# A change to a kernel

A Trainium2 kernel in raw Bass for eight cores. Each change is traced through the code before it is run; then its result is given, and at the end why.

## The inputs

From the reference program:

~~~python
D_MODEL = 1024
BATCH = 8
SEQ = 2048
DEPTH = 4
DEC_BATCH = 128
DEC_SEQ = 4
PAST_LEN = 16384
PAGE_SIZE = 128
W_A = D_MODEL
N_BLK_A = 8
BLK_A = W_A // N_BLK_A
W_B = D_MODEL
CONV_A = 4
CONV_B = 3
LRU_C = 8.0
ALPHA = (2.0 * DEPTH) ** 0.25
BETA = (8.0 * DEPTH) ** -0.25
LN_EPS = 1e-6
N_IN = 2 * W_A + 4 * W_B + 2 * D_MODEL
SPLITS = (W_A, 2 * W_A, 2 * W_A + W_B, 2 * W_A + 2 * W_B, 2 * W_A + 3 * W_B,
          2 * W_A + 4 * W_B, 2 * W_A + 4 * W_B + D_MODEL)
kernel_name = "hybrid_rglru_shortconv_adaln_deepnorm_step"
def setup_inputs(seed: int = 0) -> dict:
    key = jax.random.key(seed)
    ks = jax.random.split(key, 24)
    nrm = jax.random.normal
    f32 = jnp.float32
    a0 = jax.random.uniform(ks[12], (DEPTH, W_A), f32, 0.9, 0.999)
    return {
        "x_prompt": nrm(ks[0], (BATCH, SEQ, D_MODEL), f32),
        "x_sample": nrm(ks[1], (DEC_BATCH, DEC_SEQ, D_MODEL), f32),
        "state_rglru_h": 0.5 * nrm(ks[2], (DEPTH, DEC_BATCH, W_A), f32),
        "state_rglru_conv": nrm(ks[3], (DEPTH, DEC_BATCH, CONV_A - 1, W_A), f32),
        "state_sconv": 0.5 * nrm(ks[4], (DEPTH, DEC_BATCH, CONV_B - 1, W_B), f32),
        "c_prompt": nrm(ks[5], (BATCH, D_MODEL), f32),
        "c_sample": nrm(ks[6], (DEC_BATCH, D_MODEL), f32),
        "w_c": 0.5 * D_MODEL ** -0.5 * nrm(ks[7], (DEPTH, D_MODEL, 3 * D_MODEL), f32),
        "b_c": 0.01 * nrm(ks[8], (DEPTH, 3 * D_MODEL), f32),
        "w_in": D_MODEL ** -0.5 * nrm(ks[9], (DEPTH, D_MODEL, N_IN), f32),
        "conv_a_w": CONV_A ** -0.5 * nrm(ks[10], (DEPTH, CONV_A, W_A), f32),
        "conv_a_b": 0.01 * nrm(ks[11], (DEPTH, W_A), f32),
        "w_r": BLK_A ** -0.5 * nrm(ks[13], (DEPTH, N_BLK_A, BLK_A, BLK_A), f32),
        "b_r": 0.01 * nrm(ks[14], (DEPTH, W_A), f32),
        "w_i": BLK_A ** -0.5 * nrm(ks[15], (DEPTH, N_BLK_A, BLK_A, BLK_A), f32),
        "b_i": 0.01 * nrm(ks[16], (DEPTH, W_A), f32),
        "lru_lambda": jnp.log(a0) - jnp.log1p(-a0),
        "conv_b_w": CONV_B ** -0.5 * nrm(ks[17], (DEPTH, CONV_B, W_B), f32),
        "w_a_out": BETA * W_A ** -0.5 * nrm(ks[18], (DEPTH, W_A, D_MODEL), f32),
        "w_b_out": BETA * W_B ** -0.5 * nrm(ks[19], (DEPTH, W_B, D_MODEL), f32),
        "w_o": BETA * D_MODEL ** -0.5 * nrm(ks[20], (DEPTH, D_MODEL, D_MODEL), f32),
        "ln_g": 1.0 + 0.05 * nrm(ks[21], (DEPTH, D_MODEL), f32),
        "ln_b": 0.01 * nrm(ks[22], (DEPTH, D_MODEL), f32),
    }
~~~

## The kernel

This version passes the check below. Parts that the changes do not touch are left out, as marked.

~~~python
import contextlib
import numpy as np
import concourse.bass as bass
import concourse.mybir as mybir
from concourse.bass_utils import run_bass_kernel_spmd
F32 = mybir.dt.float32
BF16 = mybir.dt.bfloat16
AF = mybir.ActivationFunctionType
ALU = mybir.AluOpType
D = 1024
NCH = 8
DEPTH = 4
NCORES = 8
SEQ = 2048
NSB = 16
ST = 4
ALPHA = (2.0 * DEPTH) ** 0.25
LN_EPS = 1e-6
UNITS_PER_LAYER = 45
TW = 1088
NWB = 6
DMA_US = 3.3
class Buf:
    __slots__ = ("name", "w", "rs", "const", "solo")
    def __init__(self, name, solo=False):
        self.name = name
        self.solo = solo
        self.w = None
        self.rs = []
        self.const = False
class Op:
    __slots__ = ("eng", "fn", "deps", "sem", "val", "inc", "cost", "lat", "tbl", "idx", "start", "finish", "dma", "lock", "xfer")
ENGS = ("pe", "act", "dve", "pool", "sp")
SYNC_LAT = 0.08
TBL_SWITCH = 1.3
WINDOW = 100
PRIO_Q = 0.4
HOLD = 8
class Prog:
    def __init__(self, nc, stack):
        self.nc = nc
        self.stack = stack
        self.q = {e: [] for e in ENGS}
        self.esem = {e: stack.enter_context(nc.semaphore("sem_" + e)) for e in ENGS}
        self.dsem = {}
        self.dcnt = {}
        self.finals = []
        self.nops = 0
    def add(self, eng, fn, reads=(), writes=(), dma=None, cost=0.3, lat=0.0, tbl=0, lock=False, xfer=0.0):
        deps = []
        for b in reads:
            if b.w is not None:
                deps.append(b.w)
            if b.solo:
                deps.extend(r for r in b.rs if r.eng != eng)
        for b in writes:
            if b.w is not None:
                deps.append(b.w)
            deps.extend(b.rs)
        op = Op()
        op.eng = eng
        op.fn = fn
        op.cost = cost
        op.lat = lat
        op.tbl = tbl
        op.idx = self.nops
        self.nops += 1
        op.dma = dma
        op.lock = lock
        op.xfer = xfer
        op.start = None
        op.finish = None
        if dma is None:
            op.sem = self.esem[eng]
            op.val = None
            op.inc = 1
        else:
            if dma not in self.dsem:
                self.dsem[dma] = self.stack.enter_context(self.nc.semaphore("dsem_" + dma))
                self.dcnt[dma] = 0
            self.dcnt[dma] += 16
            op.sem = self.dsem[dma]
            op.val = self.dcnt[dma]
            op.inc = 16
        seen = set()
        dl = []
        for d in deps:
            if id(d) not in seen and d is not op:
                seen.add(id(d))
                dl.append(d)
        op.deps = dl
        for b in reads:
            if not b.const:
                b.rs.append(op)
        for b in writes:
            b.w = op
            b.rs = []
        self.q[eng].append(op)
        return op
# ... lines 100 to 209 left out
            def _(e):
                run("pe", e)
            @block.scalar
            def _(e):
                run("act", e)
            @block.vector
            def _(e):
                run("dve", e)
            @block.gpsimd
            def _(e):
                run("pool", e)
            @block.sync
            def _(e):
                run("sp", e)
def bc_last(ap, n):
    return bass.AP(ap.tensor, ap.offset, [list(x) for x in ap.ap] + [[0, n]])
def build_program():
    nc = bass.Bass("TRN2", target_bir_lowering=False, dynamic_dma_scratch_size=8192)
    with contextlib.ExitStack() as stack:
        _build(nc, stack)
    return nc
def _build(nc, stack):
    P = Prog(nc, stack)
    def dram(name, shape, kind):
        return nc.dram_tensor(name, shape, F32, kind=kind).ap()
# ... lines 235 to 246 left out
    def sb(name, shape, dt=F32):
        return stack.enter_context(nc.sbuf_tensor(name, shape, dt))
    def grid(name):
        return [[Buf(f"{name}{c}_{n}") for n in range(3)] for c in range(NCH)]
    X = sb("X", [128, NCH, TW])
    HN = sb("HN", [128, NCH, SEQ + 64], BF16)
    YA = sb("YA", [128, NCH, TW], BF16)
    YB = sb("YB", [128, NCH, TW], BF16)
    MG = sb("MG", [128, NCH, 576], BF16)
    XB, YAB, YBB, MGB = grid("X"), grid("YA"), grid("YB"), grid("MG")
    HNB = [[Buf(f"HN{c}_{n}") for n in range(5)] for c in range(NCH)]
    WB = [sb(f"WB{i}", [128, 2048], BF16) for i in range(NWB)]
    WBB = [Buf(f"WB{i}") for i in range(NWB)]
    WG = sb("WG", [128, 2048], BF16)
    WGB = Buf("WG")
    PRM = sb("PRM", [128, NCH, 64])
    PRMB = Buf("PRM")
    SST = sb("SST", [128, NCH, 96])
    SSTB = [Buf(f"SST{c}") for c in range(NCH)]
    PST = sb("PST", [128, DEPTH, NCH, 6])
    PSTB = [[Buf(f"PST{l}_{c}") for c in range(NCH)] for l in range(DEPTH)]
    MOD = sb("MOD", [128, 2, 24, 17])
    MODB = [[Buf(f"MOD{l}_{u}") for u in range(12)] for l in range(2)]
    SCTb = sb("SCTb", [128, NCH, 17], BF16)
    SCTB = Buf("SCT")
    SH = sb("SH", [128, DEPTH, NCH])
    S1 = sb("S1", [128, DEPTH, NCH])
    HBR = sb("HBR", [128, DEPTH, NCH])
    HBI = sb("HBI", [128, DEPTH, NCH])
    DERB = Buf("DER")
    IDN = sb("IDN", [128, 128])
    IDNB = Buf("IDN")
    ONES = sb("ONES", [128, 128])
    ONESB = Buf("ONES")
    class Ring:
        def __init__(self, name, n, w, dt=F32):
            t = sb(name, [128, n * w], dt)
            self.t = t
            self.ap = [t[:, i * w:(i + 1) * w] for i in range(n)]
            self.b = [Buf(f"{name}{i}") for i in range(n)]
            self.n = n
            self.k = 0
        def next(self):
            i = self.k
            self.k = (i + 1) % self.n
            return self.ap[i], self.b[i]
    RP = {}
    for nm, n in (("AX", 2), ("TZ", 2), ("BX", 2), ("TBZ", 2), ("XA", 2), ("TR", 2), ("TI", 2), ("A", 2), ("CB", 1),
                  ("TAB", 3)):
        wide = 516 if nm in ("AX", "CB") else 512
        narrow = {"AX": 112, "CB": 96, "TAB": 128}.get(nm, 64)
        RP[nm, "p"] = Ring("P" + nm, n, wide)
        RP[nm, "s"] = Ring("S" + nm, 1 if nm == "TAB" else n, narrow)
    RP["XAb", "p"] = Ring("PXAb", 2, 512, BF16)
    RP["XAb", "s"] = Ring("SXAb", 2, 64, BF16)
    RP["R", "p"] = Ring("PR", 1, 512)
    RP["R", "s"] = Ring("SR", 1, 64)
    RP["G", "s"] = Ring("SG", 2, 64)
    LT = sb("LT", [128, 4 * 512])
    LTA = [LT[:, i * 512:(i + 1) * 512] for i in range(4)]
    LTB = [Buf(f"LT{i}") for i in range(4)]
    lt = {"k": 0, "io": 0}
    def next_lt():
        k = lt["k"]
        lt["k"] = (k + 1) % 4
        return LTA[k], LTB[k]
    def next_io():
        k = lt["io"]
        lt["io"] = 1 - k
        return k, LT[:, k * 1024:(k + 1) * 1024], LTB[2 * k:2 * k + 2]
    STA = sb("STA", [128, 4, 12])
    MV = sb("MV", [128, 4, 2])
    RS = sb("RS", [128, 4, 2])
    STB = [Buf(f"ST{i}") for i in range(2)]
    LNR = sb("LNR", [128, 2, 512])
    LNRB = [Buf(f"LNR{i}") for i in range(2)]
    SQF = sb("SQF", [128, 2, 512])
    SQFB = [Buf(f"SQF{i}") for i in range(2)]
    F32R = mybir.dt.float32r
    AXX = mybir.AxisListType.X
    PS = [stack.enter_context(nc.psum_tensor(f"PS{i}", [128, 1024], F32)) for i in range(4)]
    BANKB = [Buf(f"BANK{i}", True) for i in range(8)]
    psn = {p.name for p in PS}
    def bank(i):
        return PS[i // 2][:, (i % 2) * 512:(i % 2) * 512 + 512]
    state = {"n": 0}
    used = [0, 1, 2, 3]
    held = [0, 0, 0, 0]
    def next_pair(hold=0):
        state["n"] += 1
        n = state["n"]
        k = min((i for i in range(4) if held[i] <= n), key=lambda i: used[i])
        used[k] = n + 4
        held[k] = n + hold
        return k
    def parts(t):
        r = [(t % 2, (t % 2) * 512, 512, "p")]
        if t == 1:
            r.append((2, 1024, 64, "s"))
        return r
    def home(t, kind):
        return (t, t * 512) if kind == "p" else (4, SEQ)
    def spread(base, extra):
        out = []
        for i, x in enumerate(base):
            out += x
            out += extra.get(i, [])
        return out
    NST = 4 * DEPTH
    cast = {}
    for l in range(1, DEPTH):
# ... lines 358 to 362 left out
        for u, w in zip(us, where):
            cast.setdefault(w, []).append(("W", u))
    def step(ex, j, *atoms):
        ex[j] = ex.get(j, []) + list(atoms)
    plan = [("IN",), ("H", 0, 0), ("H", 0, 1)]
    plan += [("M", 0, u) for u in (0, 4, 1, 5, 2, 6, 3, 7)]
    plan += [("HE", 0, 0), ("HE", 0, 1), ("RX",)]
    for s in range(NST + 1):
        a, la = s % 4, s // 4
        b, lb = (s - 1) % 4, (s - 1) // 4
        y, ly = (s - 2) % 4, (s - 2) // 4
        ex = {}
# ... lines 375 to 378 left out
        if s == 0:
            step(ex, 4, ("XS",), ("LN0",))
            pass
        if s == 1:
            for i in range(4):
                step(ex, i + 1, ("M", 0, 8 + i))
        l = la + 1
        if l < DEPTH:
            eight = [("M", l, u) for u in (0, 4, 1, 5, 2, 6, 3, 7)]
# ... lines 388 to 393 left out
            for i, m in enumerate(per.get(a, [])):
                step(ex, i * 5 // 8 if s == 2 else 2 * i + 1, m)
        if s >= 2:
            if ly < DEPTH - 1:
                step(ex, -1, ("LA", y, ly))
                step(ex, 5 if s == 2 else 3, ("LB", y, ly))
            elif y < 2:
                step(ex, -1, ("LN", y, ly))
                step(ex, 5, ("Y", y))
            elif s == NST:
                step(ex, 0, ("E", 2, 0))
                step(ex, 2, ("E", 2, 1))
        if s > 2 and lb == 0:
            step(ex, 6, ("X", b))
        elif s > 2:
            for c in range(NCH):
                step(ex, c, ("XL", b, c))
        if a == 0 and la < DEPTH:
            step(ex, 6, ("SL", la))
        if a == 2:
            step(ex, 6, ("SO", la))
        if a == 0 and s > 0:
            step(ex, 4, ("PO", la - 1))
        if a == 0 and la < DEPTH:
            plan += [("G", a, la)]
        plan += ex.get(-1, [])
        for j in range(NCH):
            if s < NST:
                plan += [("A", a, la, j)]
            if s > 0:
                plan += [("BA", b, lb, j), ("BB", b, lb, j)]
            plan += cast.get((s, j), [])
            plan += ex.get(j, [])
        if s > 0:
            plan += [("P3", b, lb, jj) for jj in range(4)]
    plan += [("E", 3, 0), ("E", 3, 1)]
    xsc_d = nc.dram_tensor("xsc", [4, 128, NCH * 512], F32, kind="Internal").ap()
    XSCB = [[Buf(f"XSC{i}_{c}") for c in range(NCH)] for i in range(4)]
    scr_d = nc.dram_tensor("scr", [DEPTH * UNITS_PER_LAYER, 128, 2048], BF16, kind="Internal").ap()
    SCRB = [Buf(f"SCR{i}") for i in range(DEPTH * UNITS_PER_LAYER)]
    def units_of(at):
        k = at[0]
        if k == "M":
            return [(None, at[1] * 12 + at[2])]
        if k == "A":
            return [(at[1], at[2] * UNITS_PER_LAYER + 1 + 3 * at[3] + i) for i in range(3)]
        if k in ("BA", "BB"):
            return [(at[1], at[2] * UNITS_PER_LAYER + 25 + 2 * at[3] + (k == "BB"))]
        if k == "P3":
            return [(at[1], at[2] * UNITS_PER_LAYER + 41 + at[3])]
        return []
    def load_unit(dst, dstB, key, t, u, reads=()):
        plain = t is not None and (t > 0 or u >= UNITS_PER_LAYER) and u % UNITS_PER_LAYER > 0
        if not plain:
            srcd = wc_d[u] if t is None else wmain_d[u]
            P.add("pool", lambda e: e.dma_start(out=dst[:, :], in_=srcd), reads=reads, writes=[dstB],
                  dma=f"wb{key}", cost=0.6, lat=2.2, xfer=DMA_US)
            if t == 0 and u % UNITS_PER_LAYER > 0:
                P.add("sp", lambda e: e.dma_start(out=scr_d[u], in_=dst[:, :]), reads=[dstB], writes=[SCRB[u]],
                      dma=f"ws{key}", cost=0.4, lat=2.2, xfer=1.56)
        else:
            P.add("sp", lambda e: e.dma_start(out=dst[:, :], in_=scr_d[u]), reads=[SCRB[u]], writes=[dstB],
                  dma=f"wh{key}", cost=0.4, lat=2.2, xfer=1.56)
    casts = []
    def cast_unit(u, after):
        k = len(casts)
        rd = [after] + ([SCRB[casts[k - 8]]] if k >= 8 else [])
        P.add("pool", lambda e: e.dma_start(out=scr_d[u], in_=wmain_d[u]), reads=rd, writes=[SCRB[u]],
              dma=f"pc{k % 8}", cost=0.6, lat=2.2, xfer=DMA_US)
        casts.append(u)
    lastx = {}
    def put_x(t, c):
        n, c0 = t % 2, (t % 2) * 512
        P.add("sp", lambda e: e.dma_start(out=xsc_d[t][:, c * 512:(c + 1) * 512], in_=X[:, c, c0:c0 + 512]),
              reads=[XB[c][n]] + ([XSCB[lastx[c]][c]] if c in lastx else []), writes=[XSCB[t][c]], dma=f"xp{c}",
              cost=0.2, lat=2.2, xfer=0.8)
        lastx[c] = t
    def get_x(t, c):
        n, c0 = t % 2, (t % 2) * 512
        P.add("sp", lambda e: e.dma_start(out=X[:, c, c0:c0 + 512], in_=xsc_d[t][:, c * 512:(c + 1) * 512]),
              reads=[XSCB[t][c]], writes=[XB[c][n]], dma=f"xg{c}", cost=0.2, lat=4.0, xfer=0.8)
    seq = [u for at in plan for u in units_of(at)]
    ws = {"load": 0, "get": 0, "free": 0}
    def ws_pump():
        while ws["load"] < len(seq) and ws["load"] < ws["free"] + NWB:
            j = ws["load"]
            slot = j % NWB
            load_unit(WB[slot], WBB[slot], slot, *seq[j])
            ws["load"] += 1
    def ws_get():
        ws_pump()
        i = ws["get"]
        assert i < ws["load"]
        ws["get"] += 1
        return WB[i % NWB], WBB[i % NWB]
    def ws_release(n=1):
        ws["free"] += n
        ws_pump()
    def fs(ap):
        return ap.free_size()
    def in_ps(ap):
        return ap.tensor.name in psn
    TBL = {AF.Tanh: 1, AF.Exp: 1, AF.Sqrt: 2, AF.Ln: 3}
    def act(out, in_, func, reads, writes, bias=None, scale=None):
        kw = {}
        nap = 0
        if bias is not None:
            kw["bias"] = bias
            nap += 0 if isinstance(bias, float) else 1
        if scale is not None:
            kw["scale"] = scale
            nap += 0 if isinstance(scale, float) else 1
        cost = (0.05 if in_ps(in_) else 0.093) + 0.093 * nap + fs(out) * 0.000833
        return P.add("act", lambda e: e.activation(out=out, in_=in_, func=func, **kw), reads, writes,
                     cost=cost, lat=0.17, tbl=TBL.get(func, 0))
    def ew(eng, fn, out, ins, reads, writes, ptr=False, rate=0.00104):
        n = fs(out)
        sbuf_ins = sum(1 for a in ins if not in_ps(a))
        if eng == "pool":
            cost, lock = 0.1 + n * (0.00217 if len(ins) > 1 else 0.0009), True
        else:
            fast = len(ins) == 1 and sbuf_ins == 1 and rate < 0.001
            cost = 0.068 + n * rate + (0.06 if ptr else 0.0)
            lock = (len(ins) > 1 and sbuf_ins > 1) or fast
        return P.add(eng, fn, reads, writes, cost=cost, lat=0.16, lock=lock)
    def tt(eng, out, in0, in1, op, reads, writes):
        return ew(eng, lambda e: e.tensor_tensor(out=out, in0=in0, in1=in1, op=op), out, [in0, in1], reads, writes)
    def ts(eng, out, in0, s1, op0, reads, writes):
        return ew(eng, lambda e: e.tensor_scalar(out=out, in0=in0, scalar1=s1, scalar2=None, op0=op0), out, [in0],
                  reads, writes, rate=0.00052)
    def stt(out, in0, scalar, in1, op0, op1, reads, writes):
        return ew("dve", lambda e: e.scalar_tensor_tensor(out=out, in0=in0, scalar=scalar, in1=in1, op0=op0, op1=op1),
                  out, [in0, in1], reads, writes, ptr=not isinstance(scalar, float))
    def cp(eng, out, in_, reads, writes):
        if eng == "act":
            return act(out, in_, AF.Copy, reads, writes)
        return ew(eng, lambda e: e.tensor_copy(out=out, in_=in_), out, [in_], reads, writes,
                  rate=0.00104 if in_ps(in_) else 0.00052)
    def mm_group(out, pairs, reads, writes, per=None):
        def fn(e):
            ins = None
            n = len(pairs)
            for i, (l_, r_) in enumerate(pairs):
                ins = e.matmul(out, l_, r_, start=(i == 0), stop=(i == n - 1))
            return ins
        if per is None:
            per = max(0.0285, 0.0025 + fs(out) / 2400.0)
        return P.add("pe", fn, reads, writes, cost=per * len(pairs), lat=0.25)
    def transpose(out, in_, ident, reads, writes):
        return P.add("pe", lambda e: e.transpose(out, in_, ident), reads, writes, cost=0.16, lat=0.25)
    def v4(ap):
        return ap.rearrange("p (c b t) -> p c b t", b=NSB, t=ST)
    def bc_mid(ap, k):
        a = [list(x) for x in ap.ap]
        return bass.AP(ap.tensor, ap.offset, [a[0], [0, k]] + a[1:])
    def v3(ap, inner):
        return ap.rearrange("p (b t) -> p b t", t=inner)
    def rows_T(src_ap, nrows, eng="sp", lat=2.2):
        k, io, iob = next_io()
        P.add(eng, lambda e: e.dma_start(out=io[:nrows, :], in_=src_ap), writes=iob, dma=f"io{k}{eng}", cost=0.1, lat=lat,
              xfer=1.6)
        pr = next_pair()
# ... lines 556 to 560 left out
    def evict_T(pst, bb, nrows, dst, dstb):
        for h in range(2):
            view = pst[:, h * 512:(h + 1) * 512].rearrange("p (c r) -> p c r", r=128)[:, :, 0:nrows]
            cp("act" if h else "dve", dst(4 * h), view, [bb[h]], dstb(4 * h))
    def load_rows(src, r, o, n):
        pst, bb = rows_T(src, r, lat=8.0)
        evict_T(pst, bb, r, lambda c: X[:, c:c + 4, o:o + r], lambda c: [XB[cc][n] for cc in range(c, c + 4)])
    def load_x(t):
        for tb in range(4):
            r0 = t * 512 + tb * 128
            load_rows(xp_d[r0:r0 + 128, :], 128, (t % 2) * 512 + tb * 128, t % 2)
    def load_xs():
        load_rows(xs_d[:, :], 64, 1024, 2)
    def flat(sl):
        return sl.rearrange("p a b -> p (a b)")
    def stats(srcs, h, i, srcB):
        k = 2 * h + i
        for q in range(2):
            P.add("dve", lambda e, q=q: e.bn_stats(out=STA[:, k, 6 * q:6 * q + 6], in_=srcs[q]), [srcB[q]], [STB[h]],
                  cost=0.6, lat=0.16)
        P.add("dve", lambda e: e.bn_aggr(out=MV[:, k, :], in_=STA[:, k, :]), [STB[h]], [STB[h]], cost=0.12, lat=0.16)
    def rstd(h, eps):
        k = 2 * h
        act(RS[:, k:k + 2, 0:1], MV[:, k:k + 2, 1:2], AF.Sqrt, [STB[h]], [STB[h]], bias=float(eps))
        P.add("dve", lambda e: e.reciprocal(out=RS[:, k:k + 2, 0:1], in_=RS[:, k:k + 2, 0:1]), [STB[h]], [STB[h]],
              cost=0.12, lat=0.16)
        stt(RS[:, k:k + 2, 1:2], MV[:, k:k + 2, 0:1], -1.0, RS[:, k:k + 2, 0:1], ALU.mult, ALU.mult, [STB[h]],
            [STB[h]])
    hs = {}
    raw = []
    def raw_x(t, tb, sl, sB):
        pr = next_pair()
        bb = [BANKB[2 * pr], BANKB[2 * pr + 1]]
        for c in range(NCH):
            transpose(PS[pr][:, c * 128:(c + 1) * 128], sl[:, c // 4, (c % 4) * 128:(c % 4) * 128 + 128], IDN[:, :],
                      reads=[sB[c // 4], IDNB], writes=[bb[c // 4]])
        o = t * 512 + tb * 128
        evict_T(PS[pr], bb, 128, lambda c: X[:, c:c + 4, o:o + 128], lambda c: [XB[cc][t] for cc in range(c, c + 4)])
# ... lines 599 to 629 left out
    def entry_evict(t, h, two):
        for q in range(2):
# ... lines 632 to 640 left out
            for cc in range(4):
# ... lines 642 to 645 left out
                src = bank(bk)[:, o:o + 256]
                rd = [BANKB[bk], modb(0, c), modb(0, 8 + c)]
                if cc < 2:
                    act(hn, src, AF.Identity, rd, [HNB[c][t]], bias=MOD[:, 0, c, 0:1], scale=MOD[:, 0, 8 + c, 0:1])
                else:
                    ew("dve", lambda e, hn=hn, src=src, c=c: e.tensor_scalar(
                        out=hn, in0=src, scalar1=MOD[:, 0, 8 + c, 0:1], scalar2=MOD[:, 0, c, 0:1], op0=ALU.mult,
                        op1=ALU.add), hn, [src], rd, [HNB[c][t]], ptr=True)
    ex = {"k": 0}
    exslots = []
    def leave(t, h):
        n, c0 = t % 2, (t % 2) * 512
        l = DEPTH - 1
        if not exslots:
            gt, bt = RP["TZ", "p"], RP["BX", "p"]
            for k, (r, row) in enumerate(((gt, 11), (bt, 12))):
                rowap = prm_d[l * 16 + row:l * 16 + row + 1, :]
                src = bass.AP(rowap.tensor, rowap.offset, [[0, 128], [1, D]])
                P.add("sp", lambda e, r=r, src=src: e.dma_start(out=r.t[:, :], in_=src), writes=r.b, dma=f"gb{k}",
                      cost=0.5, lat=2.2, xfer=1.6)
            for nm in ("XA", "TR", "TI", "A"):
                exslots.append(RP[nm, "p"])
        gt, bt = RP["TZ", "p"], RP["BX", "p"]
        prs = []
        for i in range(2):
            tb = 2 * h + i
            pr = next_pair()
            prs.append(pr)
            for c in range(NCH):
                transpose(PS[pr][:, c * 128:(c + 1) * 128], X[:, c, c0 + tb * 128:c0 + tb * 128 + 128], IDN[:, :],
                          reads=[XB[c][n], IDNB], writes=[BANKB[2 * pr + c // 4]])
            stats([bank(2 * pr + q) for q in range(2)], h, i, [BANKB[2 * pr], BANKB[2 * pr + 1]])
        rstd(h, LN_EPS / (ALPHA * ALPHA))
        for i in range(2):
            tb = 2 * h + i
            pr = prs[i]
            k = ex["k"]
            ex["k"] = (k + 1) % 4
            r = exslots[k]
            o = r.t[:, :]
            act(o, PS[pr][:, :], AF.Identity, [BANKB[2 * pr], BANKB[2 * pr + 1], STB[h]], r.b,
                bias=RS[:, tb, 1:2], scale=RS[:, tb, 0:1])
            tt("dve", o, o, gt.t[:, :], ALU.mult, r.b + gt.b, r.b)
            tt("pool", o, o, bt.t[:, :], ALU.add, r.b + bt.b, r.b)
            r0 = t * 512 + tb * 128
            op = P.add("sp", lambda e, o=o, r0=r0: e.dma_start(out=yp_d[r0:r0 + 128, :], in_=o), reads=r.b,
                       dma=f"ex{k}", cost=0.5, lat=2.2, xfer=1.6)
            P.finals.append(op)
    def load_sst(l):
        pst, bb = rows_T(sst_d[l], 96)
        evict_T(pst, bb, 96, lambda c: SST[:, c:c + 4, :], lambda c: SSTB[c:c + 4])
    def store_rows(nr, src_fn, srcbufs, dst_ap):
        pr = next_pair()
        pst = PS[pr]
        bb = [BANKB[2 * pr], BANKB[2 * pr + 1]]
        for c in range(NCH):
            transpose(pst[:nr, c * 128:(c + 1) * 128], src_fn(c), IDN[:, :], reads=[srcbufs[c], IDNB],
                      writes=[bb[c // 4]])
        k, io, iob = next_io()
        for h in range(2):
            cp("act" if h else "dve", io[:nr, h * 512:(h + 1) * 512], pst[:nr, h * 512:(h + 1) * 512], [bb[h]], [iob[h]])
        op = P.add("sp", lambda e: e.dma_start(out=dst_ap, in_=io[:nr, :]), reads=iob, dma=f"so{k}", cost=0.1, lat=2.2,
                   xfer=1.6)
        P.finals.append(op)
    def store_x(t):
        for (n, c0, W, kind) in parts(t):
            xb = [XB[c][n] for c in range(NCH)]
            if kind == "p":
                for tb in range(4):
# ... lines 715 to 719 left out
    def inputs():
        P.add("sp", lambda e: e.dma_start(out=IDN[:, :], in_=ident_d), writes=[IDNB], dma="misc", cost=0.1, lat=2.2)
        P.add("pool", lambda e: e.memset(ONES[:, :], 1.0 / D), writes=[ONESB])
        P.add("act", lambda e: e.activation(out=ONES[:, :].bitcast(F32R), in_=ONES[:, :], func=AF.Copy),
              [ONESB], [ONESB])
        P.add("pool", lambda e: e.memset(PST[:, :, :, :], 0.0),
              writes=[PSTB[l][c] for l in range(DEPTH) for c in range(NCH)])
        k, io, iob = next_io()
        P.add("sp", lambda e: e.dma_start(out=io[:17, :], in_=cvec_d), writes=iob, dma="cv", cost=0.1, lat=2.2)
        pst, bb = rows_T(prm_d, 64)
        sc_ = SQF[:17, :, :].rearrange("p a b -> p (a b)")
        act(sc_, io[:17, :], AF.Tanh, iob, SQFB, scale=0.5)
        stt(io[:17, :], sc_, 1.0, io[:17, :], ALU.add, ALU.mult, iob + SQFB, iob)
        evict_T(pst, bb, 64, lambda c: PRM[:, c:c + 4, :], lambda c: [PRMB])
        pr_ = next_pair()
        pb_ = [BANKB[2 * pr_]]
        for c in range(NCH):
            transpose(PS[pr_][:, c * 17:(c + 1) * 17], io[:17, c * 128:(c + 1) * 128], IDN[:17, :17],
                      reads=iob + [IDNB], writes=pb_)
        ts("dve", SCTb[:, :, :], PS[pr_][:, 0:136].rearrange("p (c r) -> p c r", r=17), 0.5, ALU.mult, pb_, [SCTB])
        for l in range(DEPTH):
            def prm_col(i):
                return PRM[:, :, l * 16 + i]
            act(S1[:, l, :], prm_col(7), AF.Exp, [PRMB], [DERB], scale=-1.0)
        for l in range(DEPTH):
            act(S1[:, l, :], S1[:, l, :], AF.Ln, [DERB], [DERB], bias=1.0)
        for l in range(DEPTH):
            ts("dve", SH[:, l, :], S1[:, l, :], -4.0, ALU.mult, [DERB], [DERB])
            ts("dve", S1[:, l, :], S1[:, l, :], -8.0, ALU.mult, [DERB], [DERB])
            ts("dve", HBR[:, l, :], PRM[:, :, l * 16 + 5], 0.5, ALU.mult, [PRMB], [DERB])
            ts("dve", HBI[:, l, :], PRM[:, :, l * 16 + 6], 0.5, ALU.mult, [PRMB], [DERB])
            ts("dve", PRM[:, :, l * 16 + 15], PRM[:, :, l * 16 + 15], 0.25 / ALPHA, ALU.mult, [PRMB], [PRMB])
        for b in [PRMB, DERB, IDNB, ONESB, SCTB]:
            b.const = True
    def mod_unit(l, u):
        wb, wbB = ws_get()
        pr = next_pair()
        pb = [BANKB[2 * pr]]
        j0 = 2 * u
        part, cc0 = j0 // 8, j0 % 8
        for h in range(2):
            mm_group(PS[pr][:, h * 17:(h + 1) * 17],
                     [(wb[:, kc * 256 + h * 128:kc * 256 + (h + 1) * 128], SCTb[:, kc, :]) for kc in range(NCH)],
                     reads=[SCTB, wbB], writes=pb)
        ws_release(1)
        acc = PS[pr][:, 0:34].rearrange("p (c r) -> p c r", r=17)
        bias = bc_last(PRM[:, cc0:cc0 + 2, l * 16 + 13 + part], 17)
        dst = MOD[:, l % 2, j0:j0 + 2, :]
        if part == 0:
            tt("dve", dst, acc, bias, ALU.add, pb + [PRMB], [MODB[l % 2][u]])
        elif part == 1:
            stt(dst, acc, 1.0, bias, ALU.add, ALU.add, pb + [PRMB], [MODB[l % 2][u]])
        else:
            stt(dst, acc, 0.25 / ALPHA, bias, ALU.mult, ALU.add, pb + [PRMB], [MODB[l % 2][u]])
    def modb(l, j):
        return MODB[l % 2][j // 2]
    def ln_stats(n, c0, W, kind, eps):
        pr = next_pair(HOLD)
        b1, b2 = 2 * pr, 2 * pr + 1
        ps1 = bank(b1)[:, 0:W]
        ps2 = bank(b2)[:, 0:W]
        ones = ONES[:, :].bitcast(F32R)
        acc, accB = next_lt()
        for c in range(NCH):
            xs_ = X[:, c, c0:c0 + W]
            if c == 1:
                tt("dve", acc, X[:, 0, c0:c0 + W], xs_, ALU.add, [XB[0][n], XB[1][n]], [accB])
            elif c > 1 and c < NCH - 1:
                tt("dve", acc, acc, xs_, ALU.add, [accB, XB[c][n]], [accB])
            k = c % 2
            act(SQF[:, k, :], xs_, AF.Square, [XB[c][n]], [SQFB[k]])
            if k == 1:
                r = (c // 2) % 2
                sq = LNR[:, r, :].bitcast(F32R)
                tt("dve", sq, SQF[:, 0, :], SQF[:, 1, :], ALU.add, SQFB, [LNRB[r]])
                P.add("pe", lambda e, c=c, sq=sq: e.matmul(ps2, ones, sq, start=(c == 1), stop=(c == NCH - 1)),
                      reads=[LNRB[r], ONESB], writes=[BANKB[b2]], cost=0.23, lat=0.25)
        xr = LNR[:, 0, :].bitcast(F32R)
        tt("dve", xr, acc, X[:, NCH - 1, c0:c0 + W], ALU.add, [accB, XB[NCH - 1][n]], [LNRB[0]])
        P.add("pe", lambda e: e.matmul(ps1, ones, xr, start=True, stop=True),
              reads=[LNRB[0], ONESB], writes=[BANKB[b1]], cost=0.23, lat=0.25)
        MM, MMB = RP["G", "s"].next() if kind == "s" else next_lt()
        MM = MM[:, 0:W]
        R, RB = RP["R", kind].next()
# ... lines 804 to 807 left out
        for c in range(NCH):
            xs_ = X[:, c, c0:c0 + W]
            tt("dve", xs_, xs_, ps1, ALU.subtract, [XB[c][n], BANKB[b1]], [XB[c][n]])
        return R, RB
    def ln_s(eps):
        pr = next_pair(1)
        b1, b2 = 2 * pr, 2 * pr + 1
        ps1, ps2 = bank(b1)[:, 0:64], bank(b2)[:, 0:64]
        ones = ONES[:, :].bitcast(F32R)
        xb = [XB[c][2] for c in range(NCH)]
        xs_ = X[:, :, 1024:1088]
        sq = SQF[:, 0, :].rearrange("p (c w) -> p c w", w=64)
        act(sq, xs_, AF.Square, xb, [SQFB[0]])
        for v_, vB, ps, b, k in ((xs_, xb, ps1, b1, 0), (sq, [SQFB[0]], ps2, b2, 1)):
            m1_, m_ = SQF[:, 1, k * 64:k * 64 + 64], LNR[:, k, 0:64].bitcast(F32R)
            P.add("dve", lambda e, m1_=m1_, v_=v_: e.reduce_sum(out=m1_, in_=v_.rearrange("p c w -> p w c"), axis=AXX),
                  vB, [SQFB[1]], cost=0.6, lat=0.16)
            cp("dve", m_, m1_, [SQFB[1]], [LNRB[k]])
            P.add("pe", lambda e, m_=m_, ps=ps: e.matmul(ps, ones, m_, start=True, stop=True), reads=[LNRB[k], ONESB],
                  writes=[BANKB[b]], cost=0.11, lat=0.25)
        MM, MMB = RP["G", "s"].next()
        R, RB = RP["R", "s"].next()
        act(MM, ps1, AF.Square, [BANKB[b1]], [MMB])
        tt("dve", R, ps2, MM, ALU.subtract, [BANKB[b2], MMB], [RB])
        act(R, R, AF.Ln, [RB], [RB], bias=float(eps), scale=1.0)
        act(R, R, AF.Exp, [RB], [RB], scale=-0.5)
        tt("dve", xs_, xs_, bc_mid(ps1, NCH), ALU.subtract, xb + [BANKB[b1]], xb)
        return R, RB, xs_, xb
    def ln_in_s(l):
        R, RB, xs_, xb = ln_s(LN_EPS)
        t, tB = next_lt()
        t3 = t.rearrange("p (c w) -> p c w", w=64)
        tt("dve", t3, xs_, bc_mid(R, NCH), ALU.mult, xb + [RB], [tB])
        tt("dve", v4(t), v4(t), bc_last(MOD[:, l % 2, 8:16, 1:17], ST), ALU.mult,
           [tB] + [modb(l, 8 + c) for c in range(NCH)], [tB])
        hn = HN[:, :, SEQ:SEQ + 64].rearrange("p c (b t) -> p c b t", t=ST)
        tt("dve", hn, v4(t), bc_last(MOD[:, l % 2, 0:8, 1:17], ST), ALU.add,
           [tB] + [modb(l, c) for c in range(NCH)], [HNB[c][4] for c in range(NCH)])
    def ln_out_s(l):
        R, RB, xs_, xb = ln_s(LN_EPS / (ALPHA * ALPHA))
        tt("dve", xs_, xs_, bc_mid(R, NCH), ALU.mult, xb + [RB], xb)
        tt("dve", xs_, xs_, bc_last(PRM[:, :, l * 16 + 11], 64), ALU.mult, xb + [PRMB], xb)
        tt("dve", xs_, xs_, bc_last(PRM[:, :, l * 16 + 12], 64), ALU.add, xb + [PRMB], xb)
    def ln_in(l, t, n, c0, W):
        R, RB = ln_stats(n, c0, W, "p", LN_EPS)
        for c in range(NCH):
            q, qB = next_lt()
            xs_ = X[:, c, c0:c0 + W]
            tt("pool" if c % 2 == 0 else "dve", q, xs_, R, ALU.mult, [XB[c][n], RB], [qB])
            act(HN[:, c, t * 512:t * 512 + 512], q, AF.Identity, [qB, modb(l, c), modb(l, 8 + c)], [HNB[c][t]],
                bias=MOD[:, l % 2, c, 0:1], scale=MOD[:, l % 2, 8 + c, 0:1])
    def ln_out(l, n, c0, W, kind):
        R, RB = ln_stats(n, c0, W, kind, LN_EPS / (ALPHA * ALPHA))
        for c in range(NCH):
            xs_ = X[:, c, c0:c0 + W]
            tt("pool" if (c % 2 == 0 and kind == "p") else "dve", xs_, xs_, R, ALU.mult, [XB[c][n], RB], [XB[c][n]])
            act(xs_, xs_, AF.Identity, [XB[c][n], PRMB], [XB[c][n]],
                bias=PRM[:, c, l * 16 + 12:l * 16 + 13], scale=PRM[:, c, l * 16 + 11:l * 16 + 12])
    def wcol(wb, kc, o):
        return wb[:, kc * 256 + o * 128:kc * 256 + (o + 1) * 128]
    def proj2(wb, wbB, one, two, W):
        pr = next_pair()
        ids = (2 * pr, 2 * pr + 1)
        for o in range(2):
            s_, sB, n, c0 = two if o else one
            mm_group(bank(ids[o])[:, 0:W], [(wcol(wb, kc, o), s_[:, kc, c0:c0 + W]) for kc in range(NCH)],
                     reads=[wbB] + [sB[kc][n] for kc in range(NCH)], writes=[BANKB[ids[o]]])
        return [(bank(i)[:, 0:W], BANKB[i]) for i in ids]
    def p1_stage1(l, c, t, n, c0, W, kind, wA, w1, w2):
        hn, h0_ = home(t, kind)
        hh = (HN, HNB, hn, h0_)
        def sc(idx):
            return PRM[:, c, l * 16 + idx:l * 16 + idx + 1]
        AX, AXB = RP["AX", kind].next()
        TZ, TZB = RP["TZ", kind].next()
        BX, BXB = RP["BX", kind].next()
        TBZ, TBZB = RP["TBZ", kind].next()
        XA, XAB = RP["XA", kind].next()
        TR, TRB = RP["TR", kind].next()
        TI, TIB = RP["TI", kind].next()
        A, AB = RP["A", kind].next()
        CB, CBB = RP["CB", kind].next()
        XAb, XAbB = RP["XAb", kind].next()
        S, SB_ = SST, SSTB[c]
# ... lines 892 to 943 left out
        pr = next_pair()
# ... lines 945 to 954 left out
    def p1_stage2(cx):
        l, c, n, c0, W, kind, (TZ, TZB), (XA, XAB), (TR, TRB), (TI, TIB), (A, AB) = cx
        act(XA, XA, AF.Sqrt, [XAB], [XAB], bias=0.25, scale=-0.25)
# ... lines 958 to 963 left out
        else:
            S, SB_ = SST, SSTB[c]
# ... lines 966 to 979 left out
        for (n, c0, W, kind) in parts(t):
# ... lines 981 to 988 left out
    def mgo(kind):
        return (0, 0) if kind == "p" else (512, 2)
    sq = {}
    def atom_b(t, l, j, second):
        wb, wbB = ws_get()
        y, yB = (YB, YBB) if second else (YA, YAB)
        n, c0, W, kind = parts(t)[0]
        hn, h0_ = home(t, "p")
        (o, oB), (g, gB) = proj2(wb, wbB, (y, yB, n, c0), (HN, HNB, hn, h0_), W)
        T, TB = RP["TAB", kind].next()
        act(T, g, AF.Tanh, [gB], [TB], scale=0.5)
        stt(T, T, 1.0, o, ALU.add, ALU.mult, [TB, oB], [TB])
        if second:
            M, MB = m1.pop(kind)
            m0, ms = mgo(kind)
            tt("dve", MG[:, j, m0:m0 + W], M, T, ALU.add, [MB, TB], [MGB[j][ms]])
        else:
            m1[kind] = (T, TB)
        if t == 1:
            if not second:
                sq["b"] = next_pair(3)
            pr = sq["b"]
            i = int(second)
            for o in range(2):
                s_, sB, k, k0 = (y, yB, 2, 1024) if o == 0 else (HN, HNB, 4, SEQ)
                mm_group(bank(2 * pr + o)[:, i * 64:i * 64 + 64],
                         [(wcol(wb, kc, o), s_[:, kc, k0:k0 + 64]) for kc in range(NCH)],
                         reads=[wbB] + [sB[kc][k] for kc in range(NCH)], writes=[BANKB[2 * pr + o]])
            if second:
                o, g = bank(2 * pr)[:, 0:128], bank(2 * pr + 1)[:, 0:128]
                T, TB = RP["TAB", "s"].next()
                act(T, g, AF.Tanh, [BANKB[2 * pr + 1]], [TB], scale=0.5)
                stt(T, T, 1.0, o, ALU.add, ALU.mult, [TB, BANKB[2 * pr]], [TB])
                tt("dve", MG[:, j, 512:576], T[:, 0:64], T[:, 64:128], ALU.add, [TB], [MGB[j][2]])
        ws_release(1)
    def atom_p3(t, l, jj):
        wo, woB = ws_get()
        n, c0, W, kind = parts(t)[0]
        pr = next_pair()
        for o in range(2):
            j = 2 * jj + o
            po = bank(2 * pr + o)[:, 0:W]
            pB = BANKB[2 * pr + o]
            mm_group(po, [(wcol(wo, kc, o), MG[:, kc, 0:W]) for kc in range(NCH)],
                     reads=[woB] + [MGB[kc][0] for kc in range(NCH)], writes=[pB])
            xs_ = X[:, j, c0:c0 + W]
            stt(xs_, po, MOD[:, l % 2, 16 + j, 0:1], xs_, ALU.mult, ALU.add,
                [pB, modb(l, 16 + j), XB[j][n]], [XB[j][n]])
        if t == 1:
            if jj == 0:
                sq["o"] = next_pair(5)
            pr = sq["o"]
            pB = BANKB[2 * pr]
            for o in range(2):
                mm_group(bank(2 * pr)[:, (2 * jj + o) * 64:(2 * jj + o) * 64 + 64],
                         [(wcol(wo, kc, o), MG[:, kc, 512:576]) for kc in range(NCH)],
                         reads=[woB] + [MGB[kc][2] for kc in range(NCH)], writes=[pB])
            if jj == 3:
                tq, tqB = next_lt()
                xb = [XB[c][2] for c in range(NCH)]
                xs_ = X[:, :, 1024:1088]
                tt("dve", v4(tq), v4(bank(2 * pr)), bc_last(MOD[:, l % 2, 16:24, 1:17], ST), ALU.mult,
                   [pB] + [modb(l, 16 + j) for j in range(NCH)], [tqB])
                tt("dve", xs_, xs_, tq.rearrange("p (c w) -> p c w", w=64), ALU.add, [tqB] + xb, xb)
        ws_release(1)
    def gate_weights(t, l):
        load_unit(WG, WGB, "g", 0, l * UNITS_PER_LAYER)
    lastw = [IDNB]
    for at in plan:
        k = at[0]
        if k == "IN":
            inputs()
        elif k == "W":
            cast_unit(at[1], lastw[0])
        elif k == "XL":
            get_x(at[1], at[2])
        elif k == "X":
            load_x(at[1])
        elif k == "Y":
            store_x(at[1])
        elif k == "M":
            mod_unit(at[1], at[2])
        elif k == "G":
            gate_weights(at[1], at[2])
        elif k == "A":
            atom_a(at[1], at[2], at[3])
            lastw[0] = YBB[at[3]][at[1] % 2]
        elif k == "BA":
            atom_b(at[1], at[2], at[3], False)
        elif k == "BB":
            atom_b(at[1], at[2], at[3], True)
        elif k == "P3":
            atom_p3(at[1], at[2], at[3])
        elif k == "LN0":
            ln_in_s(0)
        elif k == "RX":
            for tb, sl, sB in raw:
                raw_x(0, tb, sl, sB)
        elif k == "XS":
            load_xs()
        elif k == "H":
            entry(at[1], at[2])
        elif k == "HE":
            entry_evict(at[1], at[2], hs[at[1], at[2]])
        elif k == "E":
            leave(at[1], at[2])
        elif k in ("LN", "LA", "LB"):
            for (n, c0, W, kind) in parts(at[1]):
                if kind == "s":
                    if k != "LB":
                        ln_out_s(at[2])
                    if k != "LA" and at[2] < DEPTH - 1:
                        ln_in_s(at[2] + 1)
                    continue
                if k != "LB":
                    ln_out(at[2], n, c0, W, kind)
                if k != "LA" and at[2] < DEPTH - 1:
                    ln_in(at[2] + 1, at[1], n, c0, W)
                    for c_ in range(NCH):
                        put_x(at[1], c_)
        elif k == "SL":
            load_sst(at[1])
        elif k == "SO":
            l_ = at[1]
            store_rows(96, lambda c: SST[:, c, :], SSTB, sso_d[l_])
        elif k == "PO":
            l_ = at[1]
            store_rows(6, lambda c: PST[:, l_, c, :], PSTB[l_], pst_d[l_])
# ... lines 1117 to 1119 left out
def _unit(W, cols):
    sub = W[:, cols]
    return np.ascontiguousarray(sub.reshape(8, 128, 256).transpose(1, 0, 2).reshape(128, 2048))
def _pack_weights(w_c, w_in, w_r, w_i, w_a_out, w_b_out, w_o):
    wmain = np.empty((DEPTH * UNITS_PER_LAYER, 128, 2048), np.float32)
    wc = np.empty((DEPTH * 12, 128, 2048), np.float32)
    ar = np.arange(128)
    for l in range(DEPTH):
        base = l * UNITS_PER_LAYER
        g = np.empty((128, 8, 256), np.float32)
        for c in range(8):
# ... lines 1131 to 1134 left out
        for c in range(8):
            cc = c * 128 + ar
            wmain[k] = _unit(w_in[l], np.concatenate([0 * 1024 + cc, 1 * 1024 + cc])); k += 1
            wmain[k] = _unit(w_in[l], np.concatenate([2 * 1024 + cc, 4 * 1024 + cc])); k += 1
# ... lines 1139 to 1153 left out
_NC_CACHE = {}
def kernel(x_prompt, x_sample, state_rglru_h, state_rglru_conv, state_sconv, c_prompt, c_sample,
# ... lines 1156 to 1196 left out
    R = res.results
# ... lines 1198 to 1208 left out
~~~

## The check

Each version is built for the chip and then run in the instruction-level simulator with its race detector on. The run must end, and the outputs must be finite and agree with the reference within bounds. A version can fail by a data race, a semaphore race, a deadlock, NaN or inf, wrong values, a read of memory that it has not written, or a refusal by the build. The simulator fills memory that was never written with NaN and refuses most reads of bytes that still belong to an earlier tile.

## Change 1, to the kernel above

~~~diff
--- before.py
+++ after.py
@@ -18,7 +18,7 @@
 LN_EPS = 1e-6
 UNITS_PER_LAYER = 45
 TW = 1088
-NWB = 6
+NWB = 7
 DMA_US = 3.3
 class Buf:
     __slots__ = ("name", "w", "rs", "const", "solo")
@@ -292,7 +292,7 @@
             return self.ap[i], self.b[i]
     RP = {}
     for nm, n in (("AX", 2), ("TZ", 2), ("BX", 2), ("TBZ", 2), ("XA", 2), ("TR", 2), ("TI", 2), ("A", 2), ("CB", 1),
-                  ("TAB", 3)):
+                  ("TAB", 2)):
         wide = 516 if nm in ("AX", "CB") else 512
         narrow = {"AX": 112, "CB": 96, "TAB": 128}.get(nm, 64)
         RP[nm, "p"] = Ring("P" + nm, n, wide)
@@ -318,8 +318,8 @@
     MV = sb("MV", [128, 4, 2])
     RS = sb("RS", [128, 4, 2])
     STB = [Buf(f"ST{i}") for i in range(2)]
-    LNR = sb("LNR", [128, 2, 512])
-    LNRB = [Buf(f"LNR{i}") for i in range(2)]
+    LNR = sb("LNR", [128, 1, 512])
+    LNRB = [Buf("LNR0")]
     SQF = sb("SQF", [128, 2, 512])
     SQFB = [Buf(f"SQF{i}") for i in range(2)]
     F32R = mybir.dt.float32r
@@ -406,12 +406,14 @@
         if s > 2 and lb == 0:
             step(ex, 6, ("X", b))
         elif s > 2:
-            for c in range(NCH):
+            for c in range(0, NCH, 2):
                 step(ex, c, ("XL", b, c))
         if a == 0 and la < DEPTH:
             step(ex, 6, ("SL", la))
         if a == 2:
             step(ex, 6, ("SO", la))
+        if s > 0 and s % 4 == 1 and la < DEPTH - 1:
+            step(ex, 0, ("DR", la + 1))
         if a == 0 and s > 0:
             step(ex, 4, ("PO", la - 1))
         if a == 0 and la < DEPTH:
@@ -424,9 +426,10 @@
                 plan += [("BA", b, lb, j), ("BB", b, lb, j)]
             plan += cast.get((s, j), [])
             plan += ex.get(j, [])
-        if s > 0:
+        if s == NST:
+            plan += [("PH",)]
+        elif s > 0:
             plan += [("P3", b, lb, jj) for jj in range(4)]
-    plan += [("E", 3, 0), ("E", 3, 1)]
     xsc_d = nc.dram_tensor("xsc", [4, 128, NCH * 512], F32, kind="Internal").ap()
     XSCB = [[Buf(f"XSC{i}_{c}") for c in range(NCH)] for i in range(4)]
     scr_d = nc.dram_tensor("scr", [DEPTH * UNITS_PER_LAYER, 128, 2048], BF16, kind="Internal").ap()
@@ -439,6 +442,8 @@
             return [(at[1], at[2] * UNITS_PER_LAYER + 1 + 3 * at[3] + i) for i in range(3)]
         if k in ("BA", "BB"):
             return [(at[1], at[2] * UNITS_PER_LAYER + 25 + 2 * at[3] + (k == "BB"))]
+        if k == "PH":
+            return [(3, (DEPTH - 1) * UNITS_PER_LAYER + 41 + i) for i in range(4)]
         if k == "P3":
             return [(at[1], at[2] * UNITS_PER_LAYER + 41 + at[3])]
         return []
@@ -447,7 +452,7 @@
         if not plain:
             srcd = wc_d[u] if t is None else wmain_d[u]
             P.add("pool", lambda e: e.dma_start(out=dst[:, :], in_=srcd), reads=reads, writes=[dstB],
-                  dma=f"wb{key}", cost=0.6, lat=2.2, xfer=DMA_US)
+                  dma=f"wb{key}", cost=0.6, lat=4.5, xfer=DMA_US)
             if t == 0 and u % UNITS_PER_LAYER > 0:
                 P.add("sp", lambda e: e.dma_start(out=scr_d[u], in_=dst[:, :]), reads=[dstB], writes=[SCRB[u]],
                       dma=f"ws{key}", cost=0.4, lat=2.2, xfer=1.56)
@@ -464,14 +469,18 @@
     lastx = {}
     def put_x(t, c):
         n, c0 = t % 2, (t % 2) * 512
-        P.add("sp", lambda e: e.dma_start(out=xsc_d[t][:, c * 512:(c + 1) * 512], in_=X[:, c, c0:c0 + 512]),
-              reads=[XB[c][n]] + ([XSCB[lastx[c]][c]] if c in lastx else []), writes=[XSCB[t][c]], dma=f"xp{c}",
-              cost=0.2, lat=2.2, xfer=0.8)
+        cc = (c, c + 1)
+        P.add("pool", lambda e: e.dma_start(out=xsc_d[t][:, c * 512:c * 512 + 1024].rearrange("p (c w) -> p c w", w=512),
+                                            in_=X[:, c:c + 2, c0:c0 + 512]),
+              reads=[XB[k][n] for k in cc] + ([XSCB[lastx[c]][c]] if c in lastx else []), writes=[XSCB[t][k] for k in cc],
+              dma=f"xp{c}", cost=0.6, lat=3.0, xfer=1.6)
         lastx[c] = t
     def get_x(t, c):
         n, c0 = t % 2, (t % 2) * 512
-        P.add("sp", lambda e: e.dma_start(out=X[:, c, c0:c0 + 512], in_=xsc_d[t][:, c * 512:(c + 1) * 512]),
-              reads=[XSCB[t][c]], writes=[XB[c][n]], dma=f"xg{c}", cost=0.2, lat=4.0, xfer=0.8)
+        cc = (c, c + 1)
+        P.add("pool", lambda e: e.dma_start(out=X[:, c:c + 2, c0:c0 + 512],
+                                            in_=xsc_d[t][:, c * 512:c * 512 + 1024].rearrange("p (c w) -> p c w", w=512)),
+              reads=[XSCB[t][k] for k in cc], writes=[XB[k][n] for k in cc], dma=f"xg{c}{n}", cost=0.6, lat=4.0, xfer=1.6)
     seq = [u for at in plan for u in units_of(at)]
     ws = {"load": 0, "get": 0, "free": 0}
     def ws_pump():
@@ -673,7 +682,7 @@
             prs.append(pr)
             for c in range(NCH):
                 transpose(PS[pr][:, c * 128:(c + 1) * 128], X[:, c, c0 + tb * 128:c0 + tb * 128 + 128], IDN[:, :],
-                          reads=[XB[c][n], IDNB], writes=[BANKB[2 * pr + c // 4]])
+                          reads=[XH[c][h] if t == 3 else XB[c][n], IDNB], writes=[BANKB[2 * pr + c // 4]])
             stats([bank(2 * pr + q) for q in range(2)], h, i, [BANKB[2 * pr], BANKB[2 * pr + 1]])
         rstd(h, LN_EPS / (ALPHA * ALPHA))
         for i in range(2):
@@ -686,7 +695,7 @@
             act(o, PS[pr][:, :], AF.Identity, [BANKB[2 * pr], BANKB[2 * pr + 1], STB[h]], r.b,
                 bias=RS[:, tb, 1:2], scale=RS[:, tb, 0:1])
             tt("dve", o, o, gt.t[:, :], ALU.mult, r.b + gt.b, r.b)
-            tt("pool", o, o, bt.t[:, :], ALU.add, r.b + bt.b, r.b)
+            tt("dve" if (t == 3 and h == 1) else "pool", o, o, bt.t[:, :], ALU.add, r.b + bt.b, r.b)
             r0 = t * 512 + tb * 128
             op = P.add("sp", lambda e, o=o, r0=r0: e.dma_start(out=yp_d[r0:r0 + 128, :], in_=o), reads=r.b,
                        dma=f"ex{k}", cost=0.5, lat=2.2, xfer=1.6)
@@ -743,14 +752,15 @@
             act(S1[:, l, :], prm_col(7), AF.Exp, [PRMB], [DERB], scale=-1.0)
         for l in range(DEPTH):
             act(S1[:, l, :], S1[:, l, :], AF.Ln, [DERB], [DERB], bias=1.0)
-        for l in range(DEPTH):
-            ts("dve", SH[:, l, :], S1[:, l, :], -4.0, ALU.mult, [DERB], [DERB])
-            ts("dve", S1[:, l, :], S1[:, l, :], -8.0, ALU.mult, [DERB], [DERB])
-            ts("dve", HBR[:, l, :], PRM[:, :, l * 16 + 5], 0.5, ALU.mult, [PRMB], [DERB])
-            ts("dve", HBI[:, l, :], PRM[:, :, l * 16 + 6], 0.5, ALU.mult, [PRMB], [DERB])
-            ts("dve", PRM[:, :, l * 16 + 15], PRM[:, :, l * 16 + 15], 0.25 / ALPHA, ALU.mult, [PRMB], [PRMB])
+        derive(0)
         for b in [PRMB, DERB, IDNB, ONESB, SCTB]:
             b.const = True
+    def derive(l):
+        ts("dve", SH[:, l, :], S1[:, l, :], -4.0, ALU.mult, [DERB], [DERB])
+        ts("dve", S1[:, l, :], S1[:, l, :], -8.0, ALU.mult, [DERB], [DERB])
+        ts("dve", HBR[:, l, :], PRM[:, :, l * 16 + 5], 0.5, ALU.mult, [PRMB], [DERB])
+        ts("dve", HBI[:, l, :], PRM[:, :, l * 16 + 6], 0.5, ALU.mult, [PRMB], [DERB])
+        ts("dve", PRM[:, :, l * 16 + 15], PRM[:, :, l * 16 + 15], 0.25 / ALPHA, ALU.mult, [PRMB], [PRMB])
     def mod_unit(l, u):
         wb, wbB = ws_get()
         pr = next_pair()
@@ -789,7 +799,7 @@
             k = c % 2
             act(SQF[:, k, :], xs_, AF.Square, [XB[c][n]], [SQFB[k]])
             if k == 1:
-                r = (c // 2) % 2
+                r = 0
                 sq = LNR[:, r, :].bitcast(F32R)
                 tt("dve", sq, SQF[:, 0, :], SQF[:, 1, :], ALU.add, SQFB, [LNRB[r]])
                 P.add("pe", lambda e, c=c, sq=sq: e.matmul(ps2, ones, sq, start=(c == 1), stop=(c == NCH - 1)),
@@ -819,11 +829,11 @@
         sq = SQF[:, 0, :].rearrange("p (c w) -> p c w", w=64)
         act(sq, xs_, AF.Square, xb, [SQFB[0]])
         for v_, vB, ps, b, k in ((xs_, xb, ps1, b1, 0), (sq, [SQFB[0]], ps2, b2, 1)):
-            m1_, m_ = SQF[:, 1, k * 64:k * 64 + 64], LNR[:, k, 0:64].bitcast(F32R)
+            m1_, m_ = SQF[:, 1, k * 64:k * 64 + 64], LNR[:, 0, k * 64:k * 64 + 64].bitcast(F32R)
             P.add("dve", lambda e, m1_=m1_, v_=v_: e.reduce_sum(out=m1_, in_=v_.rearrange("p c w -> p w c"), axis=AXX),
                   vB, [SQFB[1]], cost=0.6, lat=0.16)
-            cp("dve", m_, m1_, [SQFB[1]], [LNRB[k]])
-            P.add("pe", lambda e, m_=m_, ps=ps: e.matmul(ps, ones, m_, start=True, stop=True), reads=[LNRB[k], ONESB],
+            cp("dve", m_, m1_, [SQFB[1]], [LNRB[0]])
+            P.add("pe", lambda e, m_=m_, ps=ps: e.matmul(ps, ones, m_, start=True, stop=True), reads=[LNRB[0], ONESB],
                   writes=[BANKB[b]], cost=0.11, lat=0.25)
         MM, MMB = RP["G", "s"].next()
         R, RB = RP["R", "s"].next()
@@ -1051,6 +1061,29 @@
                    [pB] + [modb(l, 16 + j) for j in range(NCH)], [tqB])
                 tt("dve", xs_, xs_, tq.rearrange("p (c w) -> p c w", w=64), ALU.add, [tqB] + xb, xb)
         ws_release(1)
+    XH = [[Buf(f"XH{c}_{h}") for h in range(2)] for c in range(NCH)]
+    JK = sb("JK", [128, 2])
+    JKB = Buf("JK")
+    def last_p3():
+        t, l = 3, DEPTH - 1
+        c0 = (t % 2) * 512
+        wos = [ws_get() for _ in range(4)]
+        act(JK[:, :], IDN[:, 0:2], AF.Sqrt, [MGB[NCH - 1][0]], [JKB])
+        for h in range(2):
+            for jj in range(4):
+                wo, woB = wos[jj]
+                pr = next_pair()
+                for o in range(2):
+                    j = 2 * jj + o
+                    po = bank(2 * pr + o)[:, 0:256]
+                    pB = BANKB[2 * pr + o]
+                    mm_group(po, [(wcol(wo, kc, o), MG[:, kc, h * 256:h * 256 + 256]) for kc in range(NCH)],
+                             reads=[woB] + [MGB[kc][0] for kc in range(NCH)], writes=[pB])
+                    xs_ = X[:, j, c0 + h * 256:c0 + h * 256 + 256]
+                    stt(xs_, po, MOD[:, l % 2, 16 + j, 0:1], xs_, ALU.mult, ALU.add,
+                        [pB, modb(l, 16 + j), XB[j][t % 2]], [XH[j][h]])
+            leave(t, h)
+        ws_release(4)
     def gate_weights(t, l):
         load_unit(WG, WGB, "g", 0, l * UNITS_PER_LAYER)
     lastw = [IDNB]
@@ -1077,10 +1110,14 @@
             atom_b(at[1], at[2], at[3], False)
         elif k == "BB":
             atom_b(at[1], at[2], at[3], True)
+        elif k == "PH":
+            last_p3()
         elif k == "P3":
             atom_p3(at[1], at[2], at[3])
         elif k == "LN0":
             ln_in_s(0)
+        elif k == "DR":
+            derive(at[1])
         elif k == "RX":
             for tb, sl, sB in raw:
                 raw_x(0, tb, sl, sB)
@@ -1104,7 +1141,7 @@
                     ln_out(at[2], n, c0, W, kind)
                 if k != "LA" and at[2] < DEPTH - 1:
                     ln_in(at[2] + 1, at[1], n, c0, W)
-                    for c_ in range(NCH):
+                    for c_ in range(0, NCH, 2):
                         put_x(at[1], c_)
         elif k == "SL":
             load_sst(at[1])
~~~

### Trace

1. The diff, hunk by hunk.
   - `NWB` 6 to 7: one more `WB` slot, with keys `wb6`, `wh6`, `ws6`.
   - `TAB` "p" ring 3 to 2; the "s" ring stays at 1.
   - `LNR` and `LNRB` shrink from two slots to one.
   - Plan: `XL` only for even c; a `DR` atom at s = 1, 5, 9; `PH` replaces the last `P3` atoms and `("E", 3, h)`.
   - `units_of("PH")` gives four units. In `load_unit` the latency figure changes, which is a cost for the schedule.
   - `put_x` and `get_x` move channel pairs on the pool queue, with semaphores `xp{c}` and `xg{c}{n}`.
   - `leave` reads `XH` when t is 3, and one `tt` moves to DVE.
   - `derive(l)` is split out of `inputs`.
   - `ln_stats` and `ln_s` use the single `LNR` slot.
   - New: `XH`, `JK`, `last_p3`.
   - `put_x` is called for even c only.

2. Space is tight, so it is added in bytes per partition. X 34816, HN 33792, YA and YB 34816, MG 9216, seven WB 28672, WG 4096: 145408. PRM, SST, PST, MOD, SCTb, four derived tables, IDN, ONES: 2048+3072+768+3264+272+512+1024 = 10960, giving 156368. Wide rings: AX 4128, seven at 4096 = 28672, CB 2064, TAB 4096; narrow ones 896+3584+384+512; XAb 2304, R 2304, G 512: 205824. LT 8192, STA/MV/RS 256, LNR 2048, SQF 4096, JK 8: 220424. The Trainium skill's SBUF page gives 224 KiB active; less the 8192 of `dynamic_dma_scratch_size`, about 221,000 remain. The slack is about 600 bytes, and the change adds only 8 (+4096 −2048 −2048 +8). It fits among the printed allocations.

3. `TAB` with two slots. For j=0, `BA` takes slot 0 and keeps it in `m1`; `BB` takes slot 1 and reads both in `tt("dve", MG..., M, T...)`. For j=1, `BA` takes slot 0 again, and `writes=[TB]` makes its tanh depend on that `tt`. At most two are live at once, so nothing is overwritten early.

4. `LNR` with one slot. In `ln_stats`, c=1 writes `LNRB[0]`, PE reads it, and c=3 writes it again; `deps.extend(b.rs)` makes that wait for PE. c=5 and c=7 repeat this, then `xr` waits for the last `ps2` matmul. In `ln_s`, k=0 uses columns 0:64 and k=1 columns 64:128, both under `LNRB[0]`. Does any printed line still index slot 1? None does. Lines 804 to 807 of `ln_stats` and the entry code are left out.

5. `derive` after `b.const = True`. A const buffer records no readers, so could a later `derive(1)` overwrite what a reader still needs? It writes `SH[:,1]`, `S1[:,1]`, `HBR[:,1]`, `HBI[:,1]` and PRM column 31. Earlier unrecorded readers use layer 0: columns 0 to 15. The bytes differ. Could the strided write of PRM be taken as touching neighbours? The kernel already works on `X[:, :, 1024:1088]` beside `X[:, c, 0:512]` under separate buffers, and the bytes are disjoint.
   Inside `derive`, the `SH` read of `S1` precedes the `-8` write through `DERB.w`. The Ln on ACT is reached through the chain of `DERB` writes ending in `derive(0)`.

6. Does `derive(l)` precede its consumers? `DR` for layer 1 sits in step 0 of s=1, layer 2 at s=5, layer 3 at s=9; layer atoms `A` start at s=4, 8, 12. The other reader of column 15 is `mod_unit` with part 2, u 8 to 11. Lines 388 to 393, which place those, are left out. The printed loop uses step `2 * i + 1` except at s=2, so an atom sharing the step s%4 = 1 falls after step 0, and the special case at s=2 is later than s=1. Nothing printed places a part-2 unit earlier.

7. `put_x` pairs. Source `X[:, c:c+2, c0:c0+512]` and destination columns c·512 to c·512+1024 are both [128, 2, 512], both fp32. Dimension 0 is the partition. Reads list both `XB`, writes both `XSCB`. On `xp0`: tile 0 posts 16; tile 1 depends on `XSCB[0][0].w`, so it starts after 16 landed and posts to 32. The DMA page says two DMAs in flight on one semaphore can satisfy a wait early; here each put waits for the one before. From tile 3 back to tile 0, `lastx` gives 3, and the chain holds.

8. `get_x` pairs. `xg{c}{n}` for tiles t and t+2 share a key. The second writes `XB[c][n]` and `XB[c+1][n]`, so it depends on the writers after the first get and hence on it. The two parities have separate semaphores. Emission: at s=5, `XL(0, c)` loads slot 0 after `put_x(0)` at s=2 and after tile 2's `LB` at s=4. Channel c+1 is fetched one step earlier than before, still after those. Putting these on pool leaves data order to the semaphores, which the dependency list carries; the body of `run` is left out.

9. `last_p3` and the weight window. At s=16 all earlier units were released, so `load < free + 7` admits the last four, and four `ws_get` calls pass the assert. Units 135+41 to 135+44 with t=3 come from `scr_d`, as `P3` did.

10. `XH` is a new name for X slot 1. Who orders `stt`, which reads `XB[j][1]` and writes `XH[j][h]`? `XB[j][1].w` is the get of tile 3 at s=16, which itself waited for all readers of tile 1 (`LN` and `Y` at s=15). No slot 1 reader is emitted after it: `("E", 2, h)` uses slot 0. Half h covers columns h·256 to h·256+256, just what `leave(3, h)` transposes as tb 2h and 2h+1. The transpose depends on `XH[c][h].w`. Halves never share bytes.
   The sample part is not dropped, since t is 3.

11. PSUM in `last_p3`. Each group writes 256 columns of one bank with start and stop, tracked by a solo `BANKB`. `leave` takes pairs by the same `next_pair`; a later writer waits for all recorded readers.

12. `JK`. ACT computes the square root of `IDN[:, 0:2]`, values 0 or 1, without naming `IDNB`. Is the IDN load ordered before it? `MGB[7][0].w` follows a long chain through PE transposes that waited on `IDNB`. `JK` is written and never read.

13. `leave` on DVE for t=3, h=1: the add reads `r.b + bt.b` and writes `r.b`, SBUF only, a legal operand set. The four output rings were last used by `A` atoms at s=15, and their buffers track that.

14. Weighing: no fault appears in the printed lines. The riskiest new access is `last_p3` writing X under `XH` while `XB` still names the same bytes; it is closed by `[pB, modb(l, 16 + j), XB[j][t % 2]], [XH[j][h]]` together with the get having waited for every earlier reader. What remains is the left-out code that might use a removed `LNR` or `TAB` slot, and the slack of about 600 bytes. The forecast is a pass.

Verdict before the run: it passes the check (chance of passing: 82 in 100).

### Result

The version passed the check. It also gave the right result on a Trainium2 chip.

## Why change 1 passed

A near version failed with a semaphore race:

~~~text
SemaphoreRace: DVE (I-31379) waits for semaphore $149 dsem_xg2 >= 160, which can be met by Pool (I-35602) (incremented it to 160) and also by Pool (I-35822) (incremented it to 176): on hardware the wait may pass after either.
~~~

From that version to this one (the hunks that bear on the fault; 11 others are left out):

~~~diff
--- before.py
+++ after.py
@@ -478,5 +481,5 @@
         P.add("pool", lambda e: e.dma_start(out=X[:, c:c + 2, c0:c0 + 512],
                                             in_=xsc_d[t][:, c * 512:c * 512 + 1024].rearrange("p (c w) -> p c w", w=512)),
-              reads=[XSCB[t][k] for k in cc], writes=[XB[k][n] for k in cc], dma=f"xg{c}", cost=0.6, lat=4.0, xfer=1.6)
+              reads=[XSCB[t][k] for k in cc], writes=[XB[k][n] for k in cc], dma=f"xg{c}{n}", cost=0.6, lat=4.0, xfer=1.6)
     seq = [u for at in plan for u in units_of(at)]
     ws = {"load": 0, "get": 0, "free": 0}
~~~

The pair loads of X are where the near version broke. Issue order on Pool alone does not order the completions of two loads: `get_x` at s=14 (tile 1) and at s=15 (tile 2) write different X slots, and the later one depends on the accesses of its own slot and the `put_x` of its own tile, not on the earlier get or its readers. With `dma=f"xg{c}"` both counted on one semaphore. The tenth get of channel 2 ends at 160 and the eleventh at 176, exactly the two increments in the message. The DVE waiter is likely an `atom_p3` `stt` reading tile 1.

The line `dma=f"xg{c}{n}"` gives each slot parity its own semaphore. Two gets on one semaphore are then two tiles apart in the same slot; the second has `writes=[XB[k][n] for k in cc]`, so it waits for readers that themselves waited for the first. The rule is in the message, and the Trainium skill's DMA page states it too: two DMAs in flight on one semaphore can satisfy a wait before the first has landed. On a chip the near version could therefore read stale X; not run.

The starting kernel also had `xg{c}`, issued from SP. No printed dependency orders its neighbouring gets; likely its SP schedule did, in lines left out.

The trace in hindsight. The forecast was right. Step 8 decided it: "The two parities have separate semaphores", and a repeat on one key depends on the first get. It did not say that a shared key would have raced, and step 14 ranked `XH` as riskiest instead.

Step 13 is false: "The four output rings were last used by `A` atoms at s=15". `("E", 2, 0)` and `("E", 2, 1)` at s=16 call `leave` first, each filling two of the four `exslots`; the buffers still order it.

The space sum recounts to 220424 of about 221,000. The pass settles the build's space and the left-out `LNR` users for this check. Step 6 rested on left-out placement of modulation units, step 8 on the unseen `run`, step 12 on unseen identity values.

To carry over. When transfers into alternating slots share one completion semaphore and a wait counts one of them without the next, check that each transfer is ordered after the previous one on that semaphore has landed, or after the waits that count it; otherwise check that each slot has its own.
